# RWKV time mixing, attention and MLP layers over 512 tokens

A Trainium2 kernel in Tile, and a series of changes to it. Each change is traced through the code, then its result is given.

The kernel runs a trunk of layers for 512 tokens of width 1024: `rwkv`, `mlp`, `attention` and a second `mlp`. In `rwkv` a first loop over the eight 128-channel chunks forms token-shift mixtures and three low-rank products, and `mix` then writes high and low float32r halves into `arena` tiles, four slots to a tag. The string `PLAN` fixes the order in which projections, per-pair stages, block inverses, chunk steps and output stages are traced. The tensor engine multiplies into eight PSUM banks, the vector, scalar and GpSimd engines work on SBUF tiles, and the sync queue moves data to and from DRAM. Semaphores and slot reuse come from the recorded reads and writes of each tile, so the program order of those accesses decides what waits for what.

## The inputs

The reference program's inputs, by name, type and shape:

~~~text
x: float32 [1, 512, 1024]
a_mu: float32 [1, 6, 1024]
a_w_r: float32 [1, 1024, 1024]
a_w_k: float32 [1, 1024, 1024]
a_w_v: float32 [1, 1024, 1024]
a_w_o: float32 [1, 1024, 1024]
a_w0: float32 [1, 1024]
a_w1: float32 [1, 1024, 64]
a_w2: float32 [1, 64, 1024]
a_a0: float32 [1, 1024]
a_a1: float32 [1, 1024, 64]
a_a2: float32 [1, 64, 1024]
a_g1: float32 [1, 1024, 128]
a_g2: float32 [1, 128, 1024]
a_k_k: float32 [1, 1024]
a_k_a: float32 [1, 1024]
a_r_k: float32 [1, 16, 64]
a_lnx_g: float32 [1, 1024]
a_lnx_b: float32 [1, 1024]
b_w_kv: float32 [1024, 2048]
b_w_q: float32 [1, 1024, 1024]
b_lam: float32 [1, 4, 64]
b_subln_g: float32 [1, 128]
b_w_o: float32 [1, 1024, 1024]
rel_bias: float32 [32, 8]
mlp_w1: float32 [2, 1024, 4096]
mlp_w2: float32 [2, 4096, 1024]
ln_g: float32 [2, 2, 1024]
ln_b: float32 [2, 2, 1024]
~~~

## The kernel

This version passes the check below. Parts that the changes do not touch are left out, as marked.

~~~python
import math
from contextlib import ExitStack
import concourse.bass as bass
import concourse.tile as tile
from concourse import mybir
from concourse._compat import with_exitstack
F32 = mybir.dt.float32
F32R = mybir.dt.float32r
I32 = mybir.dt.int32
AF = mybir.ActivationFunctionType
ALU = mybir.AluOpType
AX = mybir.AxisListType
PSUM = bass.MemoryType.PSUM
DRAM = bass.MemoryType.DRAM
P = 128
D = 1024
T = 512
NT = T // P
NK = D // P
CH = 64
NCH = T // CH
HD = 64
NPAIR = 8
WCOL = 256
ALPHA = 4.0 ** 0.25
CDEC = math.exp(-0.5)
GN_EPS = 64e-5
LN_EPS = 1e-5
SUBLN_EPS = 1e-5
LAMBDA_INIT = 0.8 - 0.6 * math.exp(-0.3)
SCALE = HD ** -0.5
NEG = -1.0e30
C_ID = 0
C_MASK = 128
C_SEL = 256
C_B2 = 384
C_SM = 386
C_J = 898
NCST = 898 + 128
V_MU, V_W0, V_A0, V_KK, V_KA, V_RK, V_LG, V_LB = 0, 6, 7, 8, 9, 10, 11, 12
V_NG, V_NB = 13, 17
NVEC = 21
NAR = 1
NAFF = 1
IPOOL, FDVE, BDVE = "2", "3", ""
QB = (3, 2, 1, 0)
PLAN = "k0 r0 k1 F0 B0 F1 A0 B1 k2 A1 i0 k3 r1 m r2 r3 F2 B2 F3 v0 j0 A2 B3 s00 s01 A3 i1 v1 s02 F4 v2 s03 j1 B4 F5 v3 s04 s05 x A4 B5 s06 s07 A5 i2 F6 s10 B6 F7 A6 s11 B7 A7 i3 s12 s13 f00 f01 j2 s20 s14 f10 s21 s15 s22 s16 s23 s17 f11 j3 w0 s24 s30 f20 s25 s31 s26 s32 s27 s33 s34 f21 f30 w1 s35 s36 s37 f31"
HS, HI, HA, HF = 200, 3000, 300, 0
class Trunk:
    def __init__(self, ctx, tc, a):
        self.ctx, self.tc, self.nc, self.a = ctx, tc, tc.nc, a
        self.n = 0
        self.w4, self.nd = None, 0
    def pool(self, name, bufs=1, side=None, space=None, ctx=None):
        kw = {}
        if side is not None:
            kw["side"] = side
        if space is not None:
            kw["space"] = space
        if space is None:
            kw["reuse_waits"] = "tile"
        return (ctx or self.ctx).enter_context(self.tc.tile_pool(name=name, bufs=bufs, **kw))
    def t(self, pool, tag, shape, dt=F32, bufs=None):
        self.n += 1
        kw = {} if bufs is None else {"bufs": bufs}
        return pool.tile(list(shape), dt, tag=tag, name=f"{tag}_{self.n}", **kw)
    def mul(self, eng, out, in0, in1):
        return eng.tensor_tensor(out=out, in0=in0, in1=in1, op=ALU.mult)
    def rsqrt(self, pool, tag, v, shape, bufs=4, rows=P):
        nc = self.nc
        y = self.t(pool, tag, shape, bufs=bufs)[0:rows]
        w = self.t(pool, tag, shape, bufs=bufs)[0:rows]
        nc.vector.tensor_scalar(out=y.bitcast(I32), in0=v.bitcast(I32), scalar1=-0.5,
                                scalar2=1597463007.0, op0=ALU.mult, op1=ALU.add)
        for _ in range(3):
            nc.vector.tensor_tensor(out=w, in0=y, in1=y, op=ALU.mult)
            nc.vector.scalar_tensor_tensor(out=w, in0=w, scalar=-0.5, in1=v, op0=ALU.mult, op1=ALU.mult)
            nc.vector.scalar_tensor_tensor(out=y, in0=w, scalar=1.5, in1=y, op0=ALU.add, op1=ALU.mult)
        return y
    def split(self, hi, lo, src, lo_eng=None):
        self.nc.scalar.copy(out=hi, in_=src)
        (lo_eng or self.nc.vector).tensor_tensor(out=lo, in0=src, in1=hi, op=ALU.subtract)
    def unit(self, src, lo_eng=None):
        wp = self.wp
        if self.w4 is not None:
            self.nw += 1
            wp = self.w4 if self.nw % 8 >= 4 else wp
        hi = self.t(wp, "whi", [P, D], F32R)
        lo = self.t(wp, "wlo", [P, D], F32R)
        s = self.t(self.ws, "wst", [P, D])
        self.nc.sync.dma_start(out=s, in_=src)
        self.split(hi, lo, s, lo_eng)
        return hi, lo
    def weight(self, src, lo_eng=None):
        w = []
        for i in range(2):
            u = [z.rearrange("p (k c) -> p k c", c=WCOL) for z in self.unit(src[:, i * D:(i + 1) * D], lo_eng)]
            w += [(u[0][:, k], u[1][:, k]) for k in range(4)]
        return w
    def fourth(self, ph):
        self.w4, self.nw = self.pool("w4", 4, ctx=ph), -1
        ph.callback(lambda: setattr(self, "w4", None))
    def dense(self):
        self.nd += 1
        return self.t(self.psA, "as"[self.nd % 2], [P, T])
    def mm3(self, ps, lhs, rhs, first, last):
        (lh, ll), (rh, rl) = lhs, rhs
        mm = self.nc.tensor.matmul
        mm(ps, lh, rh, start=first, stop=False)
        mm(ps, lh, rl, start=False, stop=False)
        mm(ps, ll, rh, start=False, stop=last)
    def dbg(self, name, ap):
        d = self.a.get("dbg", {})
        if name in d:
            self.nc.sync.dma_start(out=d[name], in_=ap)
    def setup(self):
        nc, a = self.nc, self.a
        cp = self.pool("const")
        self.cp = cp
        self.cst = self.t(cp, "cst", [P, NCST])
        self.cv = self.t(cp, "cv", [P, NVEC, NK])
        nc.sync.dma_start(out=self.cv, in_=a["cvec"])
        nc.sync.dma_start(out=self.cst, in_=a["cst"])
        self.ident = self.cst[:, C_ID:C_ID + P]
        self.dr = self.pool("dr", space=DRAM)
    def wunit(self, src, kh, lo_eng=None):
        h = NK // 2
        hi = self.t(self.wp, "whi", [P, h, WCOL], F32R)
        lo = self.t(self.wp, "wlo", [P, h, WCOL], F32R)
        for i in range(0, h, 2):
            s = self.t(self.ws, "wst", [P, 2, WCOL])
            k0 = kh * h + i
            self.nc.sync.dma_start(out=s.rearrange("p k c -> p (k c)"), in_=src[:, k0 * WCOL:(k0 + 2) * WCOL])
            self.split(hi[:, i:i + 2], lo[:, i:i + 2], s, lo_eng)
        return hi, lo
    def rwkv(self):
        nc, a, tc = self.nc, self.a, self.tc
        V, S, G, PE = nc.vector, nc.scalar, nc.gpsimd, nc.tensor
        cst, cv = self.cst, self.cv
        self.kD = self.t(self.dr, "kD", [NPAIR, P, T])
        self.rD = self.t(self.dr, "rD", [NPAIR, P, T])
        self.vD = self.t(self.dr, "vD", [T, D])
        self.rnD = self.t(self.dr, "rnD", [16, T])
        self.ssD = self.t(self.dr, "ssD", [4, 4, T])
        nbD = self.t(self.dr, "nbD", [4, 16, 4, 32, 32])
        gbD = self.t(self.dr, "gbD", [4, 16, 4, 32, 32])
        self.yD = self.t(self.dr, "yD", [NPAIR, P, T])
        accD = self.t(self.dr, "accD", [NT, P, D])
        with ExitStack() as ph:
            psA = self.pool("psA", 2, space=PSUM, ctx=ph)
            psE = self.pool("psE", 2, space=PSUM, ctx=ph)
            psB = self.pool("psB", 2, space=PSUM, ctx=ph)
            lp = self.pool("lora", 1, ctx=ph)
            ip = self.pool("inv", 1, ctx=ph)
            ep = self.pool("ew", 1, ctx=ph)
            ar_ = self.pool("arena", 4, ctx=ph)
            wx = ph.enter_context(ExitStack())
            self.ws = self.pool("ws1", 3, ctx=wx)
            self.wp = self.pool("wp1", 2, ctx=wx)
            xc = ph.enter_context(ExitStack())
            xp = self.pool("xp", 1, side="right", ctx=xc)
            cvh = self.t(lp, "cvh", [P, 2, NK])
            S.activation(out=cvh, in_=cv[:, V_W0:V_A0 + 1, :], func=AF.Copy, scale=0.5)
            oka = self.t(lp, "oka", [P, NK])
            V.tensor_scalar(out=oka, in0=cv[:, V_KA, :], scalar1=-0.5, scalar2=1.0, op0=ALU.mult, op1=ALU.add)
            hka = self.t(lp, "hka", [P, NK])
            V.tensor_scalar_mul(hka, cv[:, V_KA, :], 0.5)
            nkk = self.t(lp, "nkk", [P, NK])
            V.tensor_scalar_mul(nkk, cv[:, V_KK, :], -1.0)
            self.rkb = self.t(lp, "rkb", [P, NK, 2])
            V.tensor_tensor(out=self.rkb, in0=cv[:, V_RK, :].unsqueeze(2).to_broadcast([P, NK, 2]),
                            in1=cst[:, C_B2:C_B2 + 2].unsqueeze(1).to_broadcast([P, NK, 2]), op=ALU.mult)
            self.half = self.t(lp, "half", [P, 2])
            V.memset(self.half[:, 0:1], 0.5)
            V.memset(self.half[:, 1:2], -0.5)
            self.hg = self.t(lp, "hg", [P, T])
            self.hwa = self.t(lp, "hwa", [P, T])
            self.cc = (cvh, hka, oka, nkk)
            cvm = self.t(lp, "cvm", [P, 6, NK])
            V.tensor_scalar(out=cvm, in0=cv[:, V_MU:V_MU + 6, :], scalar1=-1.0, scalar2=1.0, op0=ALU.mult, op1=ALU.add)
            def big(tag, shape, dt=F32):
                return self.t(ar_, tag, shape, dt)
            l1 = big("ba", [P, NK, 256])
            lts = [big("ba", [P, 4, T]) for _ in range(2)]
            lts = [t[:, j] for t in lts for j in range(4)]
            xt = self.t(xp, "xt", [P, NK, T + 1])
            V.memset(xt[:, :, 0:1], 0.0)
            for c in range(4):
                nc.sync.dma_start(out=xt[:, 2 * c:2 * c + 2, 1:T + 1], in_=a["xT"][:, 2 * c:2 * c + 2, :])
                nc.sync.dma_start(out=l1[:, 2 * c:2 * c + 2, :], in_=a["l1"][:, 2 * c:2 * c + 2, :])
            pw = self.t(psB, "ch", [P, T])
            pa = self.t(psB, "ch", [P, T])
            pg = self.t(psB, "yy", [P, T])
            n = 0
            for c in range(NK):
                x0 = xt[:, c, 1:T + 1]
                xx = lts[c % 2]
                G.tensor_tensor(out=xx, in0=xt[:, c, 0:T], in1=x0, op=ALU.subtract)
                for i, ps, c0, r in ((1, pw, 0, slice(0, 64)), (4, pa, 64, slice(64, P)), (5, pg, 128, slice(0, P))):
                    mx = lts[2 + n % 6]
                    n += 1
                    V.scalar_tensor_tensor(out=mx, in0=xx, scalar=cv[:, V_MU + i, c:c + 1], in1=x0,
                                           op0=ALU.mult, op1=ALU.add)
                    PE.matmul(ps[r, :], l1[:, c, c0:c0 + r.stop - r.start], mx, start=(c == 0), stop=(c == NK - 1))
            S.activation(out=self.hwa[0:64], in_=pw[0:64, :], func=AF.Tanh)
            S.activation(out=self.hg, in_=pg, func=AF.Sigmoid)
            S.copy(out=self.hwa[64:P], in_=pa[64:P, :])
            def mix(i, tag):
                his = [big(tag, [P, 4, T], F32R) for _ in range(2)]
                los = [big(tag, [P, 4, T], F32R) for _ in range(2)]
                his = [his[c // 4][:, c % 4, :] for c in range(NK)]
                los = [los[c // 4][:, c % 4, :] for c in range(NK)]
                for c in range(NK):
                    tmp = self.t(xp, "tmp", [P, T], bufs=3)
                    S.activation(out=tmp, in_=xt[:, c, 1:T + 1], func=AF.Copy, scale=cvm[:, i, c:c + 1])
                    V.scalar_tensor_tensor(out=tmp, in0=xt[:, c, 0:T], scalar=cv[:, V_MU + i, c:c + 1], in1=tmp,
                                           op0=ALU.mult, op1=ALU.add)
                    self.split(his[c], los[c], tmp)
                return his, los
            def proj_T(m, src):
                ps = [self.t(psA, "a", [P, T]) for _ in range(2)]
                for kh in range(2):
                    w = self.wunit(src, kh, G)
                    for h in range(2):
                        for k in range(4):
                            kk = 4 * kh + k
                            self.mm3(ps[h], tuple(z[:, k, h * P:(h + 1) * P] for z in w), (m[0][kk], m[1][kk]),
                                     kk == 0, kk == NK - 1)
                return ps
            mk = mix(2, "bb")
            mr = mix(0, "bc")
            def k_proj(g):
                ps = proj_T(mk, a["wk"][g])
                sqs = []
                for q in range(2):
                    p = 2 * g + q
                    ev = self.t(self.ws, "ev", [P, T], bufs=2)
                    V.tensor_copy(out=ev, in_=ps[q])
                    nc.sync.dma_start(out=self.kD[p], in_=ev)
                    sq = self.t(ep, "rnb", [P, T], bufs=2)
                    S.activation(out=sq, in_=ps[q], func=AF.Square, scale=cv[:, V_KK, p:p + 1])
                    sqs.append(sq)
                pss = self.t(psE, "e", [P, T])
                for q in range(2):
                    PE.matmul(pss[0:4, :], cst[:, C_SEL + 16 * q:C_SEL + 16 * q + 4], sqs[q], start=(q == 0), stop=(q == 1))
                ss = self.t(ep, "rnb", [P, T], bufs=2)
                V.tensor_scalar_max(ss[0:4], pss[0:4, :], 1e-24)
                s8 = self.t(lp, "s8", [P, CH], bufs=2)[0:32]
                nc.sync.dma_start(out=self.ssD[g], in_=ss[0:4])
                nc.sync.dma_start(out=s8, in_=self.ssD[g].rearrange("h (c t) -> (h c) t", t=CH))
                rn = self.rsqrt(lp, "rn", s8, [P, CH], 2, 32)
                nc.sync.dma_start(out=self.rnD[4 * g:4 * g + 4].rearrange("h (c t) -> (h c) t", t=CH), in_=rn)
            def r_proj(g):
                for h, ps in enumerate(proj_T(mr, a["wr"][g])):
                    ev = self.t(self.ws, "ev", [P, T], bufs=2)
                    S.copy(out=ev, in_=ps)
                    nc.sync.dma_start(out=self.rD[2 * g + h], in_=ev)
            def v_proj(g):
# ... lines 259 to 266 left out
                for i in range(2):
                    vr = self.t(self.ws, "ev", [P, 2, WCOL], bufs=2)
                    S.copy(out=vr, in_=ps[i])
                    nc.sync.dma_start(out=self.vD[2 * i * P:(2 * i + 2) * P, g * WCOL:(g + 1) * WCOL].rearrange("(b p) c -> p b c", p=P),
                                      in_=vr)
            grp, el, cm2 = {}, {}, None
            def start(g):
                tag = ("ba", "bc", "bb", "ba")[g]
                grp[g] = {"ab": big(tag, [P, 2, NCH, P]), "ra": [big(tag, [P, 2, NCH, P]) for _ in range(2)],
                          "nat": big(tag, [P, 2, NCH, P]), "pc": self.t(lp, "gpc", [P, 2, NCH], bufs=3),
                          "bon": self.t(lp, "bon", [P, NCH, 2], bufs=4)}
            def F(p):
                with tc.high_priority(offset=HA):
                    el[p] = self.front(ep, lp, pse, p)
            def B(p):
                with tc.high_priority(offset=HA):
                    el[p] = self.back(ep, lp, pse, p, el[p])
            def A(p):
                g, q = p // 2, p % 2
                if q == 0:
                    start(g)
                gd = grp[g]
                with tc.high_priority(offset=HA):
                    self.amat(pse, p, gd, el[p])
                    for half in range(2):
                        r0 = 64 * q + 32 * half
                        nc.sync.dma_start(out=nbD[g, :, 2 * q + half].rearrange("u s t -> s u t"),
                                          in_=gd["ab"].rearrange("p h c t -> p (h c) t")[r0:r0 + 32, :, 32 * half:32 * half + 32])
            def inv(g):
                with tc.high_priority(offset=HI):
                    self.inverse(ip, nbD[g], gbD[g], G if str(g) in IPOOL else V)
            def inv2(g):
                with tc.high_priority(offset=HI):
                    self.inverse2(cm, ((psB, "ch"), (psB, "yy"), (psA, "a"), (psA, "a"))[g], gbD[g], grp[g])
            pse = (psE, "e")
            acc = []
            def wo(g):
                if not acc:
                    for i in range(2):
                        acc.append(big("bc", [P, 2, D]))
                        nc.sync.dma_start(out=acc[i], in_=a["x"][256 * i:256 * i + 256, :].rearrange("(b p) c -> p b c", p=P))
                yhl = big("bc", [P, 2, 2, T], F32R)
                for q in range(2):
                    yt = self.t(ep, "k32", [P, T], bufs=2)
                    nc.sync.dma_start(out=yt, in_=self.yD[2 * g + q])
                    self.split(yhl[:, q, 0], yhl[:, q, 1], yt, G)
                for n in range(2):
                    ws = []
                    for q in range(2):
                        s = self.t(ep, "k32", [P, T], bufs=2)
                        nc.sync.dma_start(out=s, in_=a["wo"][2 * g + q, :, n * T:(n + 1) * T])
                        hi = self.t(ep, ("r32", "av")[n], [P, T], F32R, bufs=2)
                        lo = self.t(ep, ("rnb", "t1")[n], [P, T], F32R, bufs=2)
                        self.split(hi, lo, s, G)
                        ws.append((hi, lo))
                    for tt in range(NT):
                        ps = self.t(psA, "a", [P, T])
                        for q in range(2):
                            self.mm3(ps, tuple(yhl[:, q, i, tt * P:(tt + 1) * P] for i in range(2)), ws[q], q == 0, q == 1)
                        o = acc[tt // 2][:, tt % 2, n * T:(n + 1) * T]
                        V.scalar_tensor_tensor(out=o, in0=o, scalar=(ALPHA if g == 0 else 1.0), in1=ps, op0=ALU.mult, op1=ALU.add)
                        if g == 1:
                            nc.sync.dma_start(out=accD[tt, :, n * T:(n + 1) * T], in_=o)
            for step in PLAN.split():
                op, arg = step[0], step[1:]
                if op == "m":
                    mv = mix(3, "bb")
                    xc.close()
                    cm = self.pool("cm", 1, side="right", ctx=ph)
# ... lines 336 to 340 left out
                elif op == "s":
                    g, c = int(arg[0]), int(arg[1])
                    if c == 0:
                        grp[g]["yr"] = self.t(cm2, "yr", [P, NCH, 2, HD], bufs=2 if g else 1)
                    with tc.high_priority(offset=HS):
                        self.chunk(psB, cm, c, g, grp[g])
                elif op == "f":
                    with tc.high_priority(offset=HF):
                        self.finish(cm2, psE, int(arg[0]), grp[int(arg[0])], int(arg[1]))
                else:
                    {"k": k_proj, "r": r_proj, "v": v_proj, "F": F, "B": B, "A": A, "i": inv, "j": inv2, "w": wo}[op](int(arg))
        rp = self.pool("res", 1)
# ... lines 353 to 360 left out
        with ExitStack() as ph:
# ... lines 362 to 365 left out
            for p in range(4, 8):
                yt = self.t(yp, "yt", [P, NT, P], bufs=2)
                nc.sync.dma_start(out=yt.rearrange("p a b -> p (a b)"), in_=self.yD[p])
                hi = self.t(yp, "yh", [P, NT, P], F32R, bufs=4)
                lo = self.t(yp, "yl", [P, NT, P], F32R, bufs=4)
                self.split(hi, lo, yt)
                ys.append((hi, lo))
            for i in range(NT):
                nc.sync.dma_start(out=self.acc[i], in_=accD[i])
            for t2 in range(2):
# ... lines 376 to 382 left out
                for tt in range(2):
                    for n in range(2):
                        o = self.acc[2 * t2 + tt][:, n * T:(n + 1) * T]
                        nc.vector.tensor_tensor(out=o, in0=o, in1=pss[tt][n], op=ALU.add)
                    self.ln(0, gb, 2 * t2 + tt, False)
    def amat(self, pse, p, gd, d):
        q = p % 2
        nc, cst = self.nc, self.cst
        V, S, PE = nc.vector, nc.scalar, nc.tensor
        ru, rv = slice(64 * q, 64 * q + 64), slice(64 - 64 * q, 128 - 64 * q)
        ra, nat = gd["ra"][q], gd["nat"][:, q]
        mask = cst[:, C_MASK:C_MASK + P].unsqueeze(1).to_broadcast([P, 4, P])
        for h in range(2):
            hs = slice(64 * h, 64 * h + 64)
# ... lines 397 to 407 left out
                V.tensor_tensor(out=ra[rv, h, cs, :], in0=ps[rv], in1=mask[rv], op=ALU.mult)
        for b in range(2):
            ps = self.t(*pse, [P, 4, P])
            for c in range(4):
                PE.transpose(ps[:, c, :], d["bk"][:, 4 * b + c].rearrange("p a t -> p (a t)"), self.ident)
            S.copy(out=nat[:, 4 * b:4 * b + 4], in_=ps)
        pb = self.t(*pse, [P, NCH, 2])
        for c in range(NCH):
            PE.matmul(pb[ru, c, :], d["rk"][:, c * CH:(c + 1) * CH], self.rkb[:, p], start=True, stop=True)
        S.copy(out=gd["bon"][ru], in_=pb[ru])
    def vload(self, cm, c, g):
        r = []
        for q in range(2):
            rv = slice(64 - 64 * q, 128 - 64 * q)
            t = self.t(cm, "uv", [P, 2, HD], bufs=8)
            self.nc.sync.dma_start(out=t[rv].rearrange("p h d -> p (h d)"),
                                   in_=self.vD[c * CH:(c + 1) * CH, (2 * g + q) * P:(2 * g + q + 1) * P])
            if c == 0:
                self.nc.vector.memset(t[64 * q:64 * q + 64], 0.0)
            r.append(t)
        return r
    def inverse(self, ip, nbD, gbD, E):
        nc = self.nc
        V, S, G, PE = nc.vector, nc.scalar, nc.gpsimd, nc.tensor
        NU = self.t(ip, "nu", [P, 32, 32], bufs=2)
        GU = self.t(ip, "gu", [P, 16, 32], bufs=2)
        nc.sync.dma_start(out=GU, in_=self.a["i32"])
        nb = nbD.rearrange("u b s t -> (u b) (s t)")
        nc.sync.dma_start(out=NU.rearrange("p s t -> p (s t)"),
                          in_=bass.AP(tensor=nb.tensor, offset=nb.offset, ap=[[0, 2], [1024, 64], [1, 1024]]))
        for s in range(31):
            n, m = 31 - s, s // 2 + 1
            tm = self.t(ip, "gtm", [P, 144], bufs=3)
            tmv = tm[:, 0:m * n].rearrange("p (i t) -> p i t", t=n)
            gv = GU[:, 0:m, s + 1:32]
            E.tensor_tensor(out=tmv, in0=GU[:, 0:m, s:s + 1].to_broadcast([P, m, n]),
                            in1=NU[:, s:s + 1, s + 1:32].to_broadcast([P, m, n]), op=ALU.mult)
            E.tensor_tensor(out=gv, in0=gv, in1=tmv, op=ALU.add)
        for r in range(2):
            nc.sync.dma_start(out=gbD.rearrange("u b (j r) t -> r (u b) j t", r=2)[r], in_=GU[64 * r:64 * r + 64])
    def inverse2(self, ip, pse, gbD, gd):
        nc = self.nc
        V, S, G, PE = nc.vector, nc.scalar, nc.gpsimd, nc.tensor
        gt = self.t(ip, "gt", [P, 16, 32])
        gf = self.t(ip, "gf", [P, 16, CH], bufs=2)
        gd["gf"] = gf
        half = [(slice(64 * q + 32 * f, 64 * q + 32 * f + 32), q, f) for q in range(2) for f in range(2)]
        nc.sync.dma_start(out=gt, in_=gbD.rearrange("u b s t -> (b s) u t"))
        for R, q, f in half:
            S.copy(out=gf[R, :, 32 * f:32 * f + 32], in_=gt[R])
            if f == 1:
                G.memset(gf[R, :, 0:32], 0.0)
        gn = self.t(ip, "gn", [P, 16, 32], bufs=2)
        V.transpose(out=gn.rearrange("p u t -> p (u t)"), in_=gt.rearrange("p u t -> p (u t)"))
        ab = gd["ab"].rearrange("p h c t -> p (h c) t")
        ps = self.t(*pse, [P, 16, 32])
        for u in range(16):
            for q in range(2):
                R1, R2 = half[2 * q][0], half[2 * q + 1][0]
                PE.matmul(ps[R2, u, :], ab[R1, u, 32:64], gn[R1, u, :], start=True, stop=True)
        zs = self.t(ip, "gn", [P, 16, 32], bufs=2)
        S.copy(out=zs[half[1][0]], in_=ps[half[1][0]])
        V.tensor_copy(out=zs[half[3][0]], in_=ps[half[3][0]])
        ps = self.t(*pse, [P, 16, 32])
        for u in range(16):
            for q in range(2):
                R1, R2 = half[2 * q][0], half[2 * q + 1][0]
                PE.matmul(ps[R1, u, :], zs[R2, u, :], gt[R2, u, :], start=True, stop=True)
        S.copy(out=gf[half[0][0], :, 32:64], in_=ps[half[0][0]])
        V.tensor_copy(out=gf[half[2][0], :, 32:64], in_=ps[half[2][0]])
    def front(self, ep, lp, pse, p):
        nc, cst = self.nc, self.cst
        V, S, PE = nc.vector, nc.scalar, nc.tensor
        cols = slice(p * P, (p + 1) * P)
        cvh, hka, oka, nkk = self.cc
        wa = self.t(lp, "wa", [P, P], bufs=2)
        nc.sync.dma_start(out=wa[0:64], in_=self.a["w2"][:, cols])
        nc.sync.dma_start(out=wa[64:P], in_=self.a["a2"][:, cols])
# ... lines 486 to 490 left out
        for h in range(2):
            nc.sync.dma_start(out=rnb[64 * h:64 * h + 64], in_=self.rnD[2 * p + h:2 * p + h + 1, :].to_broadcast([64, T]))
        ps = self.t(*pse, [P, T])
        PE.matmul(ps, wa[0:64], self.hwa[0:64], start=True, stop=True)
        cs = self.t(ep, "t1", [P, T], bufs=2)
        S.activation(out=cs, in_=ps, func=AF.Tanh, bias=cvh[:, 0, p:p + 1], scale=0.5)
        S.activation(out=cs, in_=cs, func=AF.Identity, scale=0.5, bias=self.half[:, 0:1])
        V.tensor_tensor_scan(cs, cst[:, C_SM:C_SM + T], cs, 0.0, ALU.mult, ALU.add)
        E1 = self.t(ep, "e1", [P, NCH, CH + 1], bufs=2)
        V.memset(E1[:, :, 0:1], 1.0)
        cs3 = cs.rearrange("p (c t) -> p c t", t=CH)
        S.activation(out=E1[:, :, 1:CH + 1], in_=cs3, func=AF.Exp, scale=-CDEC)
        S.activation(out=cs, in_=cs, func=AF.Exp, scale=CDEC)
        ps = self.t(*pse, [P, T])
        PE.matmul(ps, wa[64:P], self.hwa[64:P], start=True, stop=True)
        av = self.t(ep, "av", [P, T], bufs=2)
        S.activation(out=av, in_=ps, func=AF.Tanh, bias=cvh[:, 1, p:p + 1], scale=0.5)
        kf = self.t(ep, "kf", [P, T])
        S.activation(out=kf, in_=av, func=AF.Identity, scale=hka[:, p:p + 1], bias=oka[:, p:p + 1])
        S.activation(out=av, in_=av, func=AF.Identity, scale=-0.5, bias=self.half[:, 1:2])
        V.scalar_tensor_tensor(out=rnb, in0=k32, scalar=nkk[:, p:p + 1], in1=rnb, op0=ALU.mult, op1=ALU.mult)
        V.tensor_tensor(out=k32, in0=k32, in1=kf, op=ALU.mult)
        return k32, r32, rnb, E1, cs, av
    def back(self, ep, lp, pse, p, f):
        nc, cst, cv = self.nc, self.cst, self.cv
        V, S, G, PE = nc.vector, nc.scalar, nc.gpsimd, nc.tensor
        q = p % 2
        k32, r32, rnb, E1, Ei, av = f
        def c3(t):
            return t.rearrange("p (c t) -> p c t", t=CH)
        ar = self.t(ep, "ar", [P, NCH, 2, CH], bufs=NAR)
        bk = self.t(ep, "bk", [P, NCH, 2, CH], bufs=NAR)
        E = V if str(p) in BDVE else G
# ... lines 524 to 528 left out
        pc = self.t(ep, "pc", [P, NCH], bufs=4)
        V.tensor_copy(out=pc.unsqueeze(2), in_=E1[:, :, CH:CH + 1])
        self.mul(E, r32, r32, k32)
        return {"ar": ar, "bk": bk, "pc": pc, "rk": r32}
    def chunk(self, psB, cm, c, g, gd):
        nc = self.nc
        V, S, G, PE = nc.vector, nc.scalar, nc.gpsimd, nc.tensor
# ... lines 536 to 540 left out
        R = [slice(0, 64), slice(64, P)]
        QH = [(q, h) for q in range(2) for h in range(2)]
        HQ = [(q, h) for h in range(2) for q in range(2)]
        if not last:
            nxt = self.vload(cm, c + 1, g)
            if c:
                sp_ = self.t(cm, "sps", [P, 2, HD], bufs=2)
                for q in range(2):
                    self.mul(G, sp_[R[q]], sv[q][R[q]], pc[R[q], :, c:c + 1].to_broadcast([64, 2, HD]))
        ch = self.t(psB, "ch", [P, 3, 2, HD])
        yy = self.t(psB, "yy", [P, 2, HD])
# ... lines 552 to 561 left out
        if not last:
            for q, h in QH:
                PE.matmul(ch[R[q], 2, h, :], nat[:, q, c, 64 * h:64 * h + 64], sv[q][:, h, :], start=True, stop=True)
            for q, h in QH:
                if c:
                    V.scalar_tensor_tensor(out=nxt[q][R[q], h], in0=ch[R[q], 2, h], scalar=pc[R[q], h, c:c + 1],
                                           in1=sp_[R[q], h], op0=ALU.mult, op1=ALU.add)
                else:
                    V.tensor_scalar_mul(nxt[q][R[q], h], ch[R[q], 2, h], pc[R[q], h, c:c + 1])
            gd["sv"] = nxt
# ... lines 572 to 574 left out
    def finish(self, cm, psE, g, gd, b):
        nc, a, cv = self.nc, self.a, self.cv
        V, S, G, PE = nc.vector, nc.scalar, nc.gpsimd, nc.tensor
        E = V if str(g) in FDVE else G
# ... lines 579 to 590 left out
        def bc(t):
            return t.unsqueeze(2).to_broadcast([P, 8, HD])
        self.mul(G, v3, v3, bc(gd["bon"][:, cs].rearrange("p c h -> p (c h)")))
        m = self.t(cm, "gm", [P, 8], bufs=2)
        V.tensor_reduce(out=m, in_=y3, axis=AX.X, op=ALU.add)
        V.tensor_scalar_mul(m, m, 1.0 / HD)
        E.tensor_tensor(out=y3, in0=y3, in1=bc(m), op=ALU.subtract)
        s2 = self.t(cm, "gs2", [P, 8], bufs=2)
        sq = self.t(psE, "e", [P, 8, HD])
        S.activation(out=sq, in_=y3, func=AF.Square)
        V.tensor_reduce(out=s2, in_=sq, axis=AX.X, op=ALU.add)
        V.tensor_scalar(out=s2, in0=s2, scalar1=1.0 / HD, scalar2=GN_EPS, op0=ALU.mult, op1=ALU.add)
        rs = self.rsqrt(cm, "gr", s2, [P, 8], 4)
        self.mul(E, y3, y3, bc(rs))
# ... lines 605 to 608 left out
        for q in range(2):
            p = 2 * g + q
            S.activation(out=yt[:, q], in_=pt[:, :, 64 * q:64 * q + 64], func=AF.Identity,
                         scale=cv[:, V_LG, p:p + 1], bias=cv[:, V_LB, p:p + 1])
        pv = self.t(psE, "e", [P, 4, P])
# ... lines 614 to 622 left out
        nc.sync.dma_start(out=self.yD[2 * g:2 * g + 2, :, 256 * b:256 * b + 256].rearrange("q p t -> p q t"), in_=y2)
    def half_out(self, w, lhs, tt, n, scale):
        ps = self.dense()
        for k in range(NK):
            self.mm3(ps[:, 0:WCOL], lhs(k, tt), w[k], k == 0, k == NK - 1)
        o = self.acc[tt][:, n * WCOL:(n + 1) * WCOL]
        self.nc.vector.scalar_tensor_tensor(out=o, in0=o, scalar=scale, in1=ps[:, 0:WCOL], op0=ALU.mult, op1=ALU.add)
    def outproj(self, w4, lhs, scale, i, final=False):
        ws = [self.weight(w4[n]) for n in range(4)]
        gb = self.ln_gb(i)
        for tt in range(NT):
            for n in range(4):
                self.half_out(ws[n], lhs, tt, n, scale)
            self.ln(i, gb, tt, final)
    def ln_gb(self, i):
        gb = self.t(self.lnp, "gb", [P, 2, D])
        self.nc.sync.dma_start(out=gb[:, 0, :], in_=self.a["lng"][i:i + 1, :].to_broadcast([P, D]))
        self.nc.sync.dma_start(out=gb[:, 1, :], in_=self.a["lnb"][i:i + 1, :].to_broadcast([P, D]))
        return gb
    def ln(self, i, gb, tt, final):
        nc, a, lp = self.nc, self.a, self.lnp
        V, S, G, PE = nc.vector, nc.scalar, nc.gpsimd, nc.tensor
# ... lines 645 to 655 left out
        def affine(j):
            V.scalar_tensor_tensor(out=x2[:, j], in0=x2[:, j], scalar=mv[:, 0:1], in1=g2[:, j], op0=ALU.subtract, op1=ALU.mult)
            V.scalar_tensor_tensor(out=x2[:, j], in0=x2[:, j], scalar=r, in1=b2[:, j], op0=ALU.mult, op1=ALU.add)
        def normalise(j):
            nm = self.t(lp, "nm", [P, 1], bufs=2)
            V.scalar_tensor_tensor(out=nm, in0=mv[:, 0:1], scalar=-1.0, in1=r, op0=ALU.mult, op1=ALU.mult)
            S.activation(out=x2[:, j], in_=x2[:, j], func=AF.Identity, scale=r, bias=nm)
# ... lines 663 to 683 left out
    def xk(self, k):
        return self.xh[k // 4][:, k % 4, :], self.xl[k // 4][:, k % 4, :]
    def proj_T(self, w, c0, ps, t0=0, t1=T):
        for k in range(NK):
            xh, xl = self.xk(k)
            self.mm3(ps[:, t0:t1], (w[k][0][:, c0:c0 + P], w[k][1][:, c0:c0 + P]), (xh[:, t0:t1], xl[:, t0:t1]),
                     k == 0, k == NK - 1)
    def proj_halves(self, ws):
        out = [self.dense() for _ in range(2 * len(ws))]
        for t0 in (0, 256):
            for i, ps in enumerate(out):
                self.proj_T(ws[i // 2], i % 2 * P, ps, t0, t0 + 256)
        return out
    def mlp(self, l, i, final=False):
        nc, a = self.nc, self.a
        V, S, G = nc.vector, nc.scalar, nc.gpsimd
# ... lines 700 to 704 left out
                def act(ps):
                    r = self.t(hp, "r", [P, T], bufs=2)
                    S.activation(out=r, in_=ps, func=AF.Relu)
                    hh = self.t(hp, "hh", [P, T], F32R, bufs=16)
                    hl = self.t(hp, "hl", [P, T], F32R, bufs=16)
                    S.activation(out=hh, in_=r, func=AF.Square)
                    self.mul(G, r, r, r)
                    V.tensor_tensor(out=hl, in0=r, in1=hh, op=ALU.subtract)
                    hs.append((hh, hl))
# ... lines 714 to 724 left out
                def lhs(k, tt):
                    return tuple(z[:, tt * P:(tt + 1) * P] for z in hs[k])
# ... lines 727 to 733 left out
    def attention(self):
        nc, a = self.nc, self.a
        V, S, G, PE = nc.vector, nc.scalar, nc.gpsimd, nc.tensor
        with ExitStack() as ph:
            ap = self.pool("att", 1, ctx=ph)
            psO = self.pool("psO", 2, space=PSUM, ctx=ph)
            def ps_a():
                return self.t(self.psA, "a", [P, T])
# ... lines 742 to 768 left out
            R = [slice(0, 64), slice(64, P)]
# ... lines 770 to 805 left out
            def bias(h):
                bt = self.t(ap, "bt", [P, T], bufs=2)
                br = self.t(ap, "br", [P, 256], bufs=2)
                src = bD[h, 256:512]
                nc.sync.dma_start(out=br, in_=bass.AP(tensor=src.tensor, offset=src.offset, ap=[[1, P], [1, 256]]))
                ps = self.t(self.psA, "s", [P, T])
                PE.matmul(ps[:, 0:256], self.cst[:, C_J:C_J + P], br, start=True, stop=True)
                S.copy(out=bt[:, 256:T], in_=ps[:, 0:256])
                V.tensor_tensor(out=bt[:, T - P:T], in0=bt[:, T - P:T], in1=am, op=ALU.add)
                V.tensor_copy(out=bt[:, 0:256], in_=bt[:, 256:257].to_broadcast([P, 256]))
                return bt
# ... lines 817 to 874 left out
            def rows(hs):
                return [(h, self.unit(a["wo2"][h], G)) for h in hs]
            def out(us, tt, scale):
                for n in range(2):
                    ps = ps_a()
                    for h, (wh, wl) in us:
                        self.mm3(ps, tuple(z[:, tt, :] for z in ys[h]), (wh[:, n * T:(n + 1) * T], wl[:, n * T:(n + 1) * T]),
                                 h == us[0][0], h == us[-1][0])
                    o = self.acc[tt][:, n * T:(n + 1) * T]
                    V.scalar_tensor_tensor(out=o, in0=o, scalar=scale, in1=ps, op0=ALU.mult, op1=ALU.add)
            def out_all(hs, scale):
                us = rows(hs)
                for tt in range(NT):
                    out(us, tt, scale)
# ... lines 889 to 904 left out
def trunk_kernel(ctx: ExitStack, tc: tile.TileContext, a):
    tr = Trunk(ctx, tc, a)
    tr.setup()
    tr.rwkv()
    tr.mlp(0, 1)
    tr.attention()
    tr.mlp(1, 3, True)
# ... lines 912 to 914 left out
    def cols(w):
        k, n = w.shape
        return np.ascontiguousarray(w.reshape(k // 1024, NK, P, n // WCOL, WCOL).transpose(0, 3, 2, 1, 4)
                                    ).reshape(k // 1024, n // WCOL, P, NK * WCOL)
    def chan(v):
        return v.reshape(-1, NK, P).transpose(2, 0, 1)
# ... lines 921 to 961 left out
def build(inputs, dbg=None):
# ... lines 963 to 966 left out
    for n, v in layout(inputs).items():
        v = np.ascontiguousarray(v)
        arrays[f"in_{n}"] = v
        a[n] = nc.dram_tensor(f"in_{n}", v.shape, mybir.dt.from_np(v.dtype), kind="ExternalInput").ap()
    a["out"] = nc.dram_tensor("out_0", (T, D), F32, kind="ExternalOutput").ap()
# ... lines 972 to 974 left out
def kernel(**inputs):
    from concourse.bass_utils import run_bass_kernel_spmd
    nc, arrays = build(inputs)
    r = run_bass_kernel_spmd(nc, [arrays], core_ids=[0])
    return r.results[0]["out_0"].reshape(1, T, D)
~~~

## The check

Each version is built for the chip and then run in the instruction-level simulator with its race detector on. The run must end, and the outputs must be finite and agree with the reference within bounds. A version can fail by a data race (a PSUM bank conflict among them), a semaphore race, a deadlock, NaN or inf, wrong values, a read of memory that it has not written, or a refusal by the build. The simulator fills memory that was never written with NaN and refuses most reads of bytes that still belong to an earlier tile. Tile gives a tile its slot at its first write; tiles of one tag take their slots in the order in which the code first writes them, while other ready work may be reordered; a deadlock over slots is found when the kernel is built.

## Change 1, to the kernel above

~~~diff
--- before.py
+++ after.py
@@ -185,9 +185,26 @@
             lts = [t[:, j] for t in lts for j in range(4)]
             xt = self.t(xp, "xt", [P, NK, T + 1])
             V.memset(xt[:, :, 0:1], 0.0)
-            for c in range(4):
-                nc.sync.dma_start(out=xt[:, 2 * c:2 * c + 2, 1:T + 1], in_=a["xT"][:, 2 * c:2 * c + 2, :])
-                nc.sync.dma_start(out=l1[:, 2 * c:2 * c + 2, :], in_=a["l1"][:, 2 * c:2 * c + 2, :])
+            for c0, c1 in ((0, 1), (1, 2), (2, 4), (4, 6), (6, 8)):
+                nc.sync.dma_start(out=xt[:, c0:c1, 1:T + 1], in_=a["xT"][:, c0:c1, :])
+                nc.sync.dma_start(out=l1[:, c0:c1, :], in_=a["l1"][:, c0:c1, :])
+            nc.sync.dma_start(out=cst, in_=a["cst"])
+            def mix(i, tag):
+                his = [big(tag, [P, 4, T], F32R) for _ in range(2)]
+                los = [big(tag, [P, 4, T], F32R) for _ in range(2)]
+                his = [his[c // 4][:, c % 4, :] for c in range(NK)]
+                los = [los[c // 4][:, c % 4, :] for c in range(NK)]
+                for c in range(NK):
+                    mix1(i, c, his[c], los[c])
+                return his, los
+            def mix1(i, c, hi, lo, xx=None):
+                tmp = self.t(xp, "tmp", [P, T], bufs=3)
+                x0 = xt[:, c, 1:T + 1]
+                if xx is None:
+                    xx = tmp
+                    G.tensor_tensor(out=xx, in0=xt[:, c, 0:T], in1=x0, op=ALU.subtract)
+                V.scalar_tensor_tensor(out=tmp, in0=xx, scalar=cv[:, V_MU + i, c:c + 1], in1=x0, op0=ALU.mult, op1=ALU.add)
+                self.split(hi, lo, tmp)
             pw = self.t(psB, "ch", [P, T])
             pa = self.t(psB, "ch", [P, T])
             pg = self.t(psB, "yy", [P, T])
~~~

The change splits the loads of `xt` and `l1` into five pieces, adds a second load of `cst`, and defines `mix` and a new `mix1` ahead of the older `mix`. Two things are to be checked: whether the second load of `cst` is ordered against every read of it, and whether the `mix` that is bound when `mk` and `mr` are built finds all that it uses.

`setup` writes the tile with `nc.sync.dma_start(out=self.cst, in_=a["cst"])`. `rwkv` reads columns 384 and 385 for `self.rkb`, then issues `nc.sync.dma_start(out=cst, in_=a["cst"])` on the same tile. One queue does not order two DMAs: the Trainium skill, "DMA: Bandwidth & Descriptors", lets only the full completion count show that data has landed. The recorded accesses supply those waits. The second load waits for the first load and for the read by `rkb`, and the later readers, such as `C_SEL` in `k_proj` and `C_SM` in `front`, wait for the second load. Both loads carry the same source.

The five ranges end at 1, 2, 4, 6 and 8, so all eight chunks of `xt` and `l1` are written. The older `def mix(i, tag):` stands after the first loop and rebinds the name before `mk = mix(2, "bb")`. Its body uses `cvm`, `cv`, `xt` and `tmp`. `cvm` is computed above, and pool `xp` stays open until `xc.close()`, which follows `mv = mix(3, "bb")`. `mix1` is never called, so it adds no instruction.

Verdict: it passes the check.

Result: the version passed the check.

## Change 2, on top of change 1

~~~diff
--- before.py
+++ after.py
@@ -120,7 +120,6 @@
         self.cst = self.t(cp, "cst", [P, NCST])
         self.cv = self.t(cp, "cv", [P, NVEC, NK])
         nc.sync.dma_start(out=self.cv, in_=a["cvec"])
-        nc.sync.dma_start(out=self.cst, in_=a["cst"])
         self.ident = self.cst[:, C_ID:C_ID + P]
         self.dr = self.pool("dr", space=DRAM)
     def wunit(self, src, kh, lo_eng=None):
@@ -168,16 +167,12 @@
             nkk = self.t(lp, "nkk", [P, NK])
             V.tensor_scalar_mul(nkk, cv[:, V_KK, :], -1.0)
             self.rkb = self.t(lp, "rkb", [P, NK, 2])
-            V.tensor_tensor(out=self.rkb, in0=cv[:, V_RK, :].unsqueeze(2).to_broadcast([P, NK, 2]),
-                            in1=cst[:, C_B2:C_B2 + 2].unsqueeze(1).to_broadcast([P, NK, 2]), op=ALU.mult)
             self.half = self.t(lp, "half", [P, 2])
             V.memset(self.half[:, 0:1], 0.5)
             V.memset(self.half[:, 1:2], -0.5)
             self.hg = self.t(lp, "hg", [P, T])
             self.hwa = self.t(lp, "hwa", [P, T])
             self.cc = (cvh, hka, oka, nkk)
-            cvm = self.t(lp, "cvm", [P, 6, NK])
-            V.tensor_scalar(out=cvm, in0=cv[:, V_MU:V_MU + 6, :], scalar1=-1.0, scalar2=1.0, op0=ALU.mult, op1=ALU.add)
             def big(tag, shape, dt=F32):
                 return self.t(ar_, tag, shape, dt)
             l1 = big("ba", [P, NK, 256])
@@ -189,6 +184,8 @@
                 nc.sync.dma_start(out=xt[:, c0:c1, 1:T + 1], in_=a["xT"][:, c0:c1, :])
                 nc.sync.dma_start(out=l1[:, c0:c1, :], in_=a["l1"][:, c0:c1, :])
             nc.sync.dma_start(out=cst, in_=a["cst"])
+            V.tensor_tensor(out=self.rkb, in0=cv[:, V_RK, :].unsqueeze(2).to_broadcast([P, NK, 2]),
+                            in1=cst[:, C_B2:C_B2 + 2].unsqueeze(1).to_broadcast([P, NK, 2]), op=ALU.mult)
             def mix(i, tag):
                 his = [big(tag, [P, 4, T], F32R) for _ in range(2)]
                 los = [big(tag, [P, 4, T], F32R) for _ in range(2)]
@@ -208,6 +205,8 @@
             pw = self.t(psB, "ch", [P, T])
             pa = self.t(psB, "ch", [P, T])
             pg = self.t(psB, "yy", [P, T])
+            mk = [[big("bb", [P, 4, T], F32R) for _ in range(2)] for _ in range(2)]
+            mk = [[z[c // 4][:, c % 4, :] for c in range(NK)] for z in mk]
             n = 0
             for c in range(NK):
                 x0 = xt[:, c, 1:T + 1]
@@ -219,21 +218,11 @@
                     V.scalar_tensor_tensor(out=mx, in0=xx, scalar=cv[:, V_MU + i, c:c + 1], in1=x0,
                                            op0=ALU.mult, op1=ALU.add)
                     PE.matmul(ps[r, :], l1[:, c, c0:c0 + r.stop - r.start], mx, start=(c == 0), stop=(c == NK - 1))
+                mix1(2, c, mk[0][c], mk[1][c], xx)
             S.activation(out=self.hwa[0:64], in_=pw[0:64, :], func=AF.Tanh)
-            S.activation(out=self.hg, in_=pg, func=AF.Sigmoid)
+            S.activation(out=self.hg, in_=pg, func=AF.Tanh, scale=0.5)
+            G.tensor_scalar(out=self.hg, in0=self.hg, scalar1=0.5, scalar2=0.5, op0=ALU.mult, op1=ALU.add)
             S.copy(out=self.hwa[64:P], in_=pa[64:P, :])
-            def mix(i, tag):
-                his = [big(tag, [P, 4, T], F32R) for _ in range(2)]
-                los = [big(tag, [P, 4, T], F32R) for _ in range(2)]
-                his = [his[c // 4][:, c % 4, :] for c in range(NK)]
-                los = [los[c // 4][:, c % 4, :] for c in range(NK)]
-                for c in range(NK):
-                    tmp = self.t(xp, "tmp", [P, T], bufs=3)
-                    S.activation(out=tmp, in_=xt[:, c, 1:T + 1], func=AF.Copy, scale=cvm[:, i, c:c + 1])
-                    V.scalar_tensor_tensor(out=tmp, in0=xt[:, c, 0:T], scalar=cv[:, V_MU + i, c:c + 1], in1=tmp,
-                                           op0=ALU.mult, op1=ALU.add)
-                    self.split(his[c], los[c], tmp)
-                return his, los
             def proj_T(m, src):
                 ps = [self.t(psA, "a", [P, T]) for _ in range(2)]
                 for kh in range(2):
@@ -310,8 +299,10 @@
                         nc.sync.dma_start(out=nbD[g, :, 2 * q + half].rearrange("u s t -> s u t"),
                                           in_=gd["ab"].rearrange("p h c t -> p (h c) t")[r0:r0 + 32, :, 32 * half:32 * half + 32])
             def inv(g):
+                GU = self.t(ip, "gu", [P, 16, 32], bufs=2)
+                nc.sync.dma_start(out=GU, in_=a["i32"])
                 with tc.high_priority(offset=HI):
-                    self.inverse(ip, nbD[g], gbD[g], G if str(g) in IPOOL else V)
+                    self.inverse(ip, GU, nbD[g], gbD[g], G if str(g) in IPOOL else V)
             def inv2(g):
                 with tc.high_priority(offset=HI):
                     self.inverse2(cm, ((psB, "ch"), (psB, "yy"), (psA, "a"), (psA, "a"))[g], gbD[g], grp[g])
@@ -443,12 +434,10 @@
                 self.nc.vector.memset(t[64 * q:64 * q + 64], 0.0)
             r.append(t)
         return r
-    def inverse(self, ip, nbD, gbD, E):
+    def inverse(self, ip, GU, nbD, gbD, E):
         nc = self.nc
         V, S, G, PE = nc.vector, nc.scalar, nc.gpsimd, nc.tensor
         NU = self.t(ip, "nu", [P, 32, 32], bufs=2)
-        GU = self.t(ip, "gu", [P, 16, 32], bufs=2)
-        nc.sync.dma_start(out=GU, in_=self.a["i32"])
         nb = nbD.rearrange("u b s t -> (u b) (s t)")
         nc.sync.dma_start(out=NU.rearrange("p s t -> p (s t)"),
                           in_=bass.AP(tensor=nb.tensor, offset=nb.offset, ap=[[0, 2], [1024, 64], [1, 1024]]))
~~~

The change leaves one load of `cst`, with `rkb` computed after it, fills `mk` inside the first loop, replaces the older `mix`, forms the sigmoid from Tanh, and loads `GU` in `inv`. Two things are to be checked: whether every read of `cst` follows its load, and whether the first four `bb` tiles are released when the remaining `mix(2, "bb")` needs their slots.

`setup` now only slices `cst` for `self.ident`, which issues nothing. Between `setup` and `nc.sync.dma_start(out=cst, in_=a["cst"])` the lines of `rwkv` read `cv`, set constants and load `xt` and `l1`. `self.rkb` is computed on the line after the load, and the uses of `C_SEL`, `C_SM`, `C_MASK` and `self.ident` come from `PLAN` steps and other code traced later. Each of these reads therefore has an earlier writer to wait for.

The first loop fills four `bb` tiles, all the slots of that tag. Their accessors are the two instructions of `split`, for chunks 0 to 3 in one pair and 4 to 7 in the other. `mk = mix(2, "bb")` then rebinds `mk`, so no later line touches the first four. Their releases depend on loop instructions alone, and those need no later tile. The new tiles receive the slots, and `k_proj` reads the new ones.

The Tanh form equals the sigmoid: 0.5·tanh(x/2) + 0.5. Its GpSimd step works on `self.hg` in SBUF, as required by the Trainium skill, "PSUM — Partial Sum Buffer". `GU` is loaded before `inverse` reads it.

Verdict: it passes the check.

Result: the version passed the check.

## Change 3, on top of change 2

~~~diff
--- before.py
+++ after.py
@@ -233,7 +233,6 @@
                             self.mm3(ps[h], tuple(z[:, k, h * P:(h + 1) * P] for z in w), (m[0][kk], m[1][kk]),
                                      kk == 0, kk == NK - 1)
                 return ps
-            mk = mix(2, "bb")
             mr = mix(0, "bc")
             def k_proj(g):
                 ps = proj_T(mk, a["wk"][g])
~~~

The change deletes `mk = mix(2, "bb")`, so `k_proj` reads the `mk` tiles filled in the first loop. Two things are to be checked: whether `mix1(2, ...)` with `xx` from `lts` writes every slice of `mk` with the values `k_proj` needs, and whether the `bb` tiles stay held until the last `k_proj` and are free for `mix(3, "bb")`.

In the first loop `xx` is `lts[c % 2]`, holding `xt[:, c, 0:T]` minus `x0`. The three low-rank mixtures go to `lts[2 + n % 6]`, indices 2 to 7, so they never overwrite it. `mix1(2, c, mk[0][c], mk[1][c], xx)` forms `xx` times column `V_MU + 2` plus `x0`, and `split` writes the high and the low half. With `c` from 0 to 7, tile `c // 4` and slice `c % 4` cover both tiles of each half. `proj_T` reads `m[0][kk]` and `m[1][kk]` for `kk` from 0 to 7, so every slice it reads has been written.

The `mk` tiles take all four `bb` slots, and a release waits for every accessor, including the matmuls of `k0`, `k1`, `k2` and `k3`. In `PLAN` all four steps precede `m`, where `mix(3, "bb")` asks for four more tiles. Those first writes wait for the matmuls, and no k step needs anything from step `m`. The slots come free and the waiting ends.

Verdict: it passes the check.

Result: the version passed the check.

## Change 4, on top of change 2

~~~diff
--- before.py
+++ after.py
@@ -173,6 +173,8 @@
             self.hg = self.t(lp, "hg", [P, T])
             self.hwa = self.t(lp, "hwa", [P, T])
             self.cc = (cvh, hka, oka, nkk)
+            cvm = self.t(lp, "cvm", [P, 6, NK])
+            V.tensor_scalar(out=cvm, in0=cv[:, V_MU:V_MU + 6, :], scalar1=-1.0, scalar2=1.0, op0=ALU.mult, op1=ALU.add)
             def big(tag, shape, dt=F32):
                 return self.t(ar_, tag, shape, dt)
             l1 = big("ba", [P, NK, 256])
@@ -233,7 +235,6 @@
                             self.mm3(ps[h], tuple(z[:, k, h * P:(h + 1) * P] for z in w), (m[0][kk], m[1][kk]),
                                      kk == 0, kk == NK - 1)
                 return ps
-            mk = mix(2, "bb")
             mr = mix(0, "bc")
             def k_proj(g):
                 ps = proj_T(mk, a["wk"][g])
~~~

The change restores the tile `cvm` and the instruction that computes it, and deletes `mk = mix(2, "bb")`. Two things are to be checked: whether pool `lora` can hold `cvm` and release it given the accesses that remain, and whether the `mk` slices written by `mix1` in the first loop are complete and still held when `k_proj` reads them.

`cvm` has shape `[P, 6, NK]` in F32, which is 6 × 8 × 4 = 192 bytes per partition in `lora`. The kernel printed at the top carries the same tile beside the same other `lora` tiles and fits. The added `mk` tiles share the four existing `bb` slots, so they enlarge no pool. The writer of `cvm` reads `cv[:, V_MU:V_MU + 6, :]`, loaded whole in `setup`. Since `mix` now goes through `mix1`, nothing reads `cvm`. Its single accessor is its writer, no second tile uses the tag, and nothing can wait on its slot.

The `mk` slices are written by `mix1(2, c, mk[0][c], mk[1][c], xx)` for all eight `c`: two tiles of four slices for each half. The value is the shifted difference times its `V_MU + 2` column plus `x0`, split by `split`. `proj_T` reads the same eight indices. The tiles stay held until the matmuls of `k3`, the last k step in `PLAN`. Step `m` comes after it, and only there does `mix(3, "bb")` ask for the four slots.

Verdict: it passes the check.

Result: the version passed the check.

## Change 5, on top of change 2

~~~diff
--- before.py
+++ after.py
@@ -167,6 +167,8 @@
             nkk = self.t(lp, "nkk", [P, NK])
             V.tensor_scalar_mul(nkk, cv[:, V_KK, :], -1.0)
             self.rkb = self.t(lp, "rkb", [P, NK, 2])
+            V.tensor_tensor(out=self.rkb, in0=cv[:, V_RK, :].unsqueeze(2).to_broadcast([P, NK, 2]),
+                            in1=cst[:, C_B2:C_B2 + 2].unsqueeze(1).to_broadcast([P, NK, 2]), op=ALU.mult)
             self.half = self.t(lp, "half", [P, 2])
             V.memset(self.half[:, 0:1], 0.5)
             V.memset(self.half[:, 1:2], -0.5)
@@ -184,8 +186,6 @@
                 nc.sync.dma_start(out=xt[:, c0:c1, 1:T + 1], in_=a["xT"][:, c0:c1, :])
                 nc.sync.dma_start(out=l1[:, c0:c1, :], in_=a["l1"][:, c0:c1, :])
             nc.sync.dma_start(out=cst, in_=a["cst"])
-            V.tensor_tensor(out=self.rkb, in0=cv[:, V_RK, :].unsqueeze(2).to_broadcast([P, NK, 2]),
-                            in1=cst[:, C_B2:C_B2 + 2].unsqueeze(1).to_broadcast([P, NK, 2]), op=ALU.mult)
             def mix(i, tag):
                 his = [big(tag, [P, 4, T], F32R) for _ in range(2)]
                 los = [big(tag, [P, 4, T], F32R) for _ in range(2)]
@@ -233,7 +233,6 @@
                             self.mm3(ps[h], tuple(z[:, k, h * P:(h + 1) * P] for z in w), (m[0][kk], m[1][kk]),
                                      kk == 0, kk == NK - 1)
                 return ps
-            mk = mix(2, "bb")
             mr = mix(0, "bc")
             def k_proj(g):
                 ps = proj_T(mk, a["wk"][g])
@@ -438,6 +437,8 @@
         nc = self.nc
         V, S, G, PE = nc.vector, nc.scalar, nc.gpsimd, nc.tensor
         NU = self.t(ip, "nu", [P, 32, 32], bufs=2)
+        GU = self.t(ip, "gu", [P, 16, 32], bufs=2)
+        nc.sync.dma_start(out=GU, in_=self.a["i32"])
         nb = nbD.rearrange("u b s t -> (u b) (s t)")
         nc.sync.dma_start(out=NU.rearrange("p s t -> p (s t)"),
                           in_=bass.AP(tensor=nb.tensor, offset=nb.offset, ap=[[0, 2], [1024, 64], [1, 1024]]))
~~~

The change moves the computation of `rkb` ahead of the loads, allocates and loads a `GU` inside `inverse`, and deletes `mk = mix(2, "bb")`. Two things are to be checked: whether the two `gu` slots serve the tiles that `inv` and `inverse` allocate in each call, and whether the columns of `cst` that `rkb` reads have been written by then.

`inv` takes one `gu` tile and loads it, and `inverse` then rebinds its parameter `GU` to a second `gu` tile with its own load of `a["i32"]`. The tag has `bufs=2`. The first tile of each call has its load as only accessor, so its slot comes free without `inverse`. The second is freed after the closing stores to `gbD`. Four calls make eight tiles, and each can take a slot whose last user stands earlier. The values in use come from `i32`, so this place holds.

`self.rkb` reads `cst[:, C_B2:C_B2 + 2]`, columns 384 and 385. In the version it starts from, `setup` allocates `cst` without loading it. The only writer is `nc.sync.dma_start(out=cst, in_=a["cst"])`, which now stands after the multiply. A read with no earlier writer gets nothing to wait for. The recorded edge runs the other way: the load overwrites what the multiply reads and waits for it. The multiply therefore always takes bytes of `cst` that no instruction has written, and `rkb` would be formed from them.

Verdict: it reads memory that it has not written, or goes out of bounds.

Result: the version read memory that it had not written, or went out of bounds.

~~~text
RuntimeError: Attempt to read data for sbuf tensor cst_1_58 (id: 6) accessed memory that's uninitialized
~~~

## Change 6, on top of change 2

~~~diff
--- before.py
+++ after.py
@@ -120,6 +120,7 @@
         self.cst = self.t(cp, "cst", [P, NCST])
         self.cv = self.t(cp, "cv", [P, NVEC, NK])
         nc.sync.dma_start(out=self.cv, in_=a["cvec"])
+        nc.sync.dma_start(out=self.cst, in_=a["cst"])
         self.ident = self.cst[:, C_ID:C_ID + P]
         self.dr = self.pool("dr", space=DRAM)
     def wunit(self, src, kh, lo_eng=None):
@@ -233,7 +234,6 @@
                             self.mm3(ps[h], tuple(z[:, k, h * P:(h + 1) * P] for z in w), (m[0][kk], m[1][kk]),
                                      kk == 0, kk == NK - 1)
                 return ps
-            mk = mix(2, "bb")
             mr = mix(0, "bc")
             def k_proj(g):
                 ps = proj_T(mk, a["wk"][g])
~~~

The change restores the load of `cst` in `setup`, keeps the later load, and deletes `mk = mix(2, "bb")`. Two things are to be checked: whether the two loads of `cst` are ordered against each other and against its readers, and whether the `mk` tiles filled in the first loop hold what `k_proj` reads until its last call.

`setup` issues `nc.sync.dma_start(out=self.cst, in_=a["cst"])`, and `rwkv` issues `nc.sync.dma_start(out=cst, in_=a["cst"])` on the same tile. Between them the lines read `cv`, set constants and load `xt` and `l1`; slicing `self.ident` issues nothing. The Trainium skill, "DMA: Bandwidth & Descriptors", says that placing two DMAs on one queue is not enough to order them. The recorded write-after-write edge makes the second wait for the first one's completion. `self.rkb`, on the next line, and the readers in `k_proj`, `front` and `amat` wait for the second load. No read lies between the loads, and both bring identical bytes.

The four `mk` tiles are filled in the first loop for `c` from 0 to 7, slice `c % 4` of tile `c // 4` in each half, with `xx` times the `V_MU + 2` column plus `x0`. `proj_T` reads those eight slices. Release waits for the matmuls of `k0` to `k3`, and `PLAN` places `m`, whose `mix(3, "bb")` needs the four slots, after `k3`. The contents therefore last until the final read.

Verdict: it passes the check.

Result: the version passed the check.
